# A change to a kernel

A Trainium2 kernel in raw Bass. Each change is traced through the code before it is run; then its result is given, and at the end why.

## The inputs

From the reference program:

~~~python
D_MODEL = 1024
BATCH = 1
SEQ = 256
DEPTH = 2
DEC_BATCH = 8
DEC_SEQ = 1
PAST_LEN = 2048
PAGE_SIZE = 128
POOL_WIDTH = D_MODEL // 2
LRU_WIDTH = D_MODEL - POOL_WIDTH
MIX_WIDTH = POOL_WIDTH + LRU_WIDTH
IN_WIDTH = POOL_WIDTH + 2 * LRU_WIDTH
POOL_WINDOWS = (2, 4, 8, 16)
N_POOL_GROUPS = len(POOL_WINDOWS)
POOL_GROUP_DIM = POOL_WIDTH // N_POOL_GROUPS
POOL_BUF = max(POOL_WINDOWS) - 1
N_LRU_HEADS = 8
LRU_HEAD_DIM = LRU_WIDTH // N_LRU_HEADS
CONV_WIDTH = 4
LRU_C = 8.0
D_FF = 128 * int(round(8 * D_MODEL / 3 / 128))
N_MOD = 9
ALPHA = (2 * DEPTH) ** 0.25
BETA = (8 * DEPTH) ** -0.25
LN_EPS = 1e-5
kernel_name = "hybrid_pool_rglru_macaron_deepnorm_step"
_drawn_inputs = setup_inputs
def setup_inputs(seed: int = 0) -> dict:
    key = jax.random.key(seed)
    ks = jax.random.split(key, 32)
    f32 = jnp.float32
    n = lambda k, s, sc: jax.random.normal(k, s, f32) * sc
    u = jax.random.uniform(ks[20], (DEPTH, LRU_WIDTH), f32, 0.9, 0.999)
    s = u ** (1.0 / LRU_C)
    lam = jnp.log(s) - jnp.log1p(-s)
    return {
        "x_prompt": n(ks[0], (BATCH, SEQ, D_MODEL), 1.0),
        "x_sample": n(ks[1], (DEC_BATCH, DEC_SEQ, D_MODEL), 1.0),
        "state_pool": n(ks[2], (DEPTH, DEC_BATCH, POOL_BUF, POOL_WIDTH), 1.0),
        "state_conv": n(ks[3], (DEPTH, DEC_BATCH, CONV_WIDTH - 1, LRU_WIDTH), 1.0),
        "state_rglru": n(ks[4], (DEPTH, DEC_BATCH, LRU_WIDTH), 0.5),
        "c_prompt": n(ks[5], (BATCH, D_MODEL), 1.0),
        "c_sample": n(ks[6], (DEC_BATCH, D_MODEL), 1.0),
        "w_ada": n(ks[7], (DEPTH, D_MODEL, N_MOD * D_MODEL), 0.1 * D_MODEL ** -0.5),
        "b_ada": n(ks[8], (DEPTH, N_MOD * D_MODEL), 0.01),
        "ffn1_wgu": n(ks[9], (DEPTH, D_MODEL, 2 * D_FF), D_MODEL ** -0.5),
        "ffn1_wdown": n(ks[10], (DEPTH, D_FF, D_MODEL), BETA * D_FF ** -0.5),
        "w_in": n(ks[11], (DEPTH, D_MODEL, IN_WIDTH), D_MODEL ** -0.5),
        "w_out": n(ks[12], (DEPTH, MIX_WIDTH, D_MODEL), BETA * MIX_WIDTH ** -0.5),
        "w_pool": n(ks[13], (DEPTH, N_POOL_GROUPS, POOL_GROUP_DIM, POOL_GROUP_DIM), POOL_GROUP_DIM ** -0.5),
        "pool_scale": 1.0 + n(ks[14], (DEPTH, POOL_WIDTH), 0.1),
        "conv_w": n(ks[15], (DEPTH, CONV_WIDTH, LRU_WIDTH), CONV_WIDTH ** -0.5),
        "conv_b": n(ks[16], (DEPTH, LRU_WIDTH), 0.01),
        "w_rg_a": n(ks[17], (DEPTH, N_LRU_HEADS, LRU_HEAD_DIM, LRU_HEAD_DIM), LRU_HEAD_DIM ** -0.5),
        "b_rg_a": n(ks[18], (DEPTH, LRU_WIDTH), 0.01),
        "w_rg_x": n(ks[19], (DEPTH, N_LRU_HEADS, LRU_HEAD_DIM, LRU_HEAD_DIM), LRU_HEAD_DIM ** -0.5),
        "b_rg_x": n(ks[21], (DEPTH, LRU_WIDTH), 0.01),
        "lru_lambda": lam,
        "ffn2_wgu": n(ks[22], (DEPTH, D_MODEL, 2 * D_FF), D_MODEL ** -0.5),
        "ffn2_wdown": n(ks[23], (DEPTH, D_FF, D_MODEL), BETA * D_FF ** -0.5),
        "ln_g": 1.0 + n(ks[24], (DEPTH, 3, D_MODEL), 0.02),
        "ln_b": n(ks[25], (DEPTH, 3, D_MODEL), 0.02),
    }
def setup_inputs(seed=0):
    import zlib
    import numpy as np
    out = dict(_drawn_inputs(seed))
    spreads = {}
    factors = {'b_rg_a': 26.194, 'b_rg_x': 8.0}
    for name, (base, spread) in spreads.items():
        noise = np.random.default_rng([zlib.crc32(name.encode()), seed]).standard_normal(out[name].shape)
        drawn = base * np.exp(spread * noise) if base else spread * noise
        out[name] = __import__('jax').numpy.asarray(drawn.astype(out[name].dtype))
    for name, factor in factors.items():
        out[name] = (out[name] * factor).astype(out[name].dtype)
    return out
~~~

## The kernel

This version passes the check below. Parts that the changes do not touch are left out, as marked.

~~~python
from contextlib import ExitStack
import concourse.bass as bass
from concourse import mybir
from concourse.alu_op_type import AluOpType as ALU
ACT = mybir.ActivationFunctionType
F32 = mybir.dt.float32
F32R = mybir.dt.float32r
AX_X = mybir.AxisListType.X
P = 128
SLOTS = 3
ADA_SLOTS = 4
WINDOWS = (2, 4, 8, 16)
# ... lines 13 to 23 left out
def trunk(nc: bass.Bass, x_prompt, x_sample, state_pool, state_conv, state_rglru, c_prompt, c_sample,
# ... lines 25 to 27 left out
    DEPTH, D, _ = w_in.shape
# ... lines 29 to 31 left out
    DT = D // P
    FT = ffn1_wdown.shape[1] // P
    WT = pool_scale.shape[1] // P
    BUF = state_pool.shape[2]
    CW = conv_w.shape[1]
    NMOD = w_ada.shape[2] // D
    HD = w_rg_a.shape[2]
    C = 1 + B
    ALPHA = (2 * DEPTH) ** 0.25
    EPS = 1e-5 / ALPHA ** 2
    LRU_C = 8.0
    assert (DEPTH, TP, B, DT, FT, WT, CW, HD, BUF) == (2, 256, 8, 8, 21, 4, 4, 64, 15)
    UP_UNITS, DOWN_UNITS, IN_UNITS, OUT_UNITS = FT, 12, 6, 6
    UNITS = 2 * (UP_UNITS + DOWN_UNITS) + IN_UNITS + OUT_UNITS
    UP = (0, UP_UNITS + DOWN_UNITS + IN_UNITS + OUT_UNITS)
    DOWN = (UP[0] + UP_UNITS, UP[1] + UP_UNITS)
    IN = DOWN[0] + DOWN_UNITS
    OUT = IN + IN_UNITS
    ALL_UNITS = DEPTH * UNITS
    OUT_PLAN = [(0, 2, 0), (2, 3, 0), (5, 3, 0), (0, 2, 1), (2, 3, 1), (5, 3, 1)]
    def width(g):
        u = g % UNITS
        if OUT <= u < UP[1]:
            return 4 * OUT_PLAN[u - OUT][1] * P
        if DOWN[0] <= u < IN or u >= DOWN[1]:
            return 14 * P
        return 16 * P
    S1, SC1, G1, S2, SC2, G2, S3, SC3, G3 = range(NMOD)
# ... lines 60 to 72 stand in the diff
        LOAD_BEHIND[a] = (first + 6, first + 6 + apart)
    BEHIND = {}
    for a, units in LOAD_BEHIND.items():
        for h, u in enumerate(units):
            BEHIND.setdefault(u, []).append((a, h))
    N_PARAM = 17
    N_ROWS = 12
    STATS = 3 * DEPTH
    MODS = 3 * DT + 2
    HIGHS = 3 * (DT + 1) + 2
    with ExitStack() as ctx:
        def sb(name, shape, dt=F32, c=ctx):
            return c.enter_context(nc.sbuf_tensor(name, shape, dt))
        def sem(name):
            return ctx.enter_context(nc.semaphore(name))
        raw = sb("raw", [P, SLOTS, 16 * P])
        w_hi = sb("w_hi", [P, SLOTS, 16 * P], F32R)
        w_lo = sb("w_lo", [P, SLOTS, 16 * P], F32R)
        ada_raw = sb("ada_raw", [P, ADA_SLOTS, DT // 2, D // 2])
        x = sb("x", [P, DT, T])
# ... lines 93 to 96 left out
        m_lo = sb("m_lo", [P, DT, T], F32R)
        with ExitStack() as c1:
            h_hi = sb("h_hi", [P, FT, T], F32R, c1)
            h_lo = sb("h_lo", [P, FT, T], F32R, c1)
        with ExitStack() as c2:
            win_a = sb("win_a", [P, WT, BUF + T], c=c2)
            win_b = sb("win_b", [P, WT, BUF + T], c=c2)
            up = sb("up", [P, WT, BUF + T], c=c2)
            ul = sb("ul", [P, WT, CW - 1 + T], c=c2)
            xc = sb("xc", [P, WT, T], c=c2)
            rg = sb("rg", [P, WT, T], c=c2)
            ig = sb("ig", [P, WT, T], c=c2)
            av = sb("av", [P, WT, T], c=c2)
            tt = sb("tt", [P, WT, T], c=c2)
            hs = sb("hs", [P, WT, T], c=c2)
        with ExitStack() as c3:
            sq = sb("sq", [P, DT, T], c=c3)
        with ExitStack() as c4:
            x_rows = sb("x_rows", [P, TP // P, D], c=c4)
            xs_rows = sb("xs_rows", [B, D], c=c4)
            c_rows = sb("c_rows", [C, D], c=c4)
            ys_rows = sb("ys_rows", [B, D], c=c4)
            sb("below_rows", [P, 2 * FT * T - 5 * D - DEPTH * (2 * P + 2 * WT * P)], c=c4)
            p_rows = [sb(f"p_rows{l}", [P, P], c=c4) for l in range(DEPTH)]
            q_rows = [sb(f"q_rows{l}", [P, P], c=c4) for l in range(DEPTH)]
            st_rows = [sb(f"st_rows{l}", [P, WT * P], c=c4) for l in range(DEPTH)]
            r_rows = [sb(f"r_rows{l}", [32, WT * P], c=c4) for l in range(DEPTH)]
        sb("region_h", [P, 2 * FT * T])
        gate_act = sb("gate_act", [P, T])
        h_full = sb("h_full", [P, T])
        zsum = sb("zsum", [P, T])
        rstd = sb("rstd", [P, T])
        part = sb("part", [P, HALVES, P])
        coef = sb("coef", [P, 2, DT, C])
        spare = sb("spare", [P, 1])
        mod = sb("mod", [P, NMOD, DT, C])
        cT = sb("cT", [P, DT, 32])
        ident = sb("ident", [P, P])
        mean_w = sb("mean_w", [P, P])
        shift_w = sb("shift_w", [P, P])
        eps = sb("eps", [P, 1])
        stmp = sb("stmp", [P, DT, B])
        inv_head = sb("inv_head", [P, WT, 16])
        s_rows = sb("s_rows", [P, WT * P])
        pT = sb("pT", [P, DEPTH, NMOD * DT + 6 * DT])
        qT = sb("qT", [P, DEPTH, 9 * WT])
        sp = sb("sp", [P, 10, WT])
        us = sb("us", [P, DEPTH, WT, B, BUF + 1])
        uls = sb("uls", [P, DEPTH, WT, B, CW])
        prod = sb("prod", [P, WT, B, CW])
        small = sb("small", [P, WT, B])
        h0 = sb("h0", [P, DEPTH, WT, B])
# ... lines 149 to 154 left out
        def bias_mod(l):
            return pT[:, l, 0:NMOD * DT].rearrange("p (v m) -> p v m", v=NMOD)
        def ln_g_of(l, i):
            return pT[:, l, (NMOD + i) * DT:(NMOD + i + 1) * DT]
        def ln_b_of(l, i):
            return pT[:, l, (NMOD + 3 + i) * DT:(NMOD + 4 + i) * DT]
# ... lines 161 to 168 left out
        param_landed = [sem(f"param_landed{l}") for l in range(DEPTH)]
# ... lines 170 to 180 left out
        evicted = sem("evicted")
# ... lines 182 to 184 left out
        h_hi_done = sem("h_hi_done")
        h_ready = sem("h_ready")
# ... lines 187 to 193 left out
        mod_read = sem("mod_read")
        prep_out = sem("prep_out")
        prep_read = sem("prep_read")
# ... lines 197 to 243 left out
        ada_view = w_ada.rearrange("l (s k p) (v h d) -> l v h s p k d", s=2, p=P, v=NMOD, h=HALVES)
        def ready(eng, g):
            eng.wait_ge(lo_split, g + 1)
        block = ctx.enter_context(nc.Block())
        @block.sync
        def _(sync):
            def load_unit(g):
                l, u, slot = g // UNITS, g % UNITS, g % SLOTS
                if g >= SLOTS:
                    ready(sync, g - SLOTS)
# ... lines 254 to 276 left out
            def load_ada(a, chunks):
                for c in chunks:
                    if a:
                        sync.wait_ge(ada_used, (a - 1) * CHUNKS + c + 1)
                    sync.dma_start(ada_raw[:, c], ada_view[a // NMOD, a % NMOD, c // 2, c % 2])\
# ... lines 282 to 298 left out
        def _(pool):
# ... lines 300 to 313 left out
            def load(l, dst, src):
                pool.dma_start(dst, src).then_inc(param_landed[l], 16)
            def load_rows(l):
                lw = lambda a: a[l].rearrange("(r c) -> r c", c=P)
                nb, nl = NMOD * DT, 3 * DT
                load(l, p_rows[l][0:nb, :], lw(b_ada))
                load(l, p_rows[l][nb:nb + nl, :], ln_g[l].rearrange("i (r c) -> (i r) c", c=P))
                load(l, p_rows[l][nb + nl:nb + 2 * nl, :], ln_b[l].rearrange("i (r c) -> (i r) c", c=P))
                load(l, q_rows[l][0:WT, :], lw(pool_scale))
                load(l, q_rows[l][WT:5 * WT, :], conv_w[l].rearrange("k (r c) -> (k r) c", c=P))
                for i, a in ((5, conv_b), (6, b_rg_a), (7, b_rg_x), (8, lru_lambda)):
                    load(l, q_rows[l][i * WT:(i + 1) * WT, :], lw(a))
                load(l, st_rows[l][0:B * BUF, :], state_pool[l].rearrange("b t d -> (b t) d"))
                load(l, r_rows[l][0:B * (CW - 1), :], state_conv[l].rearrange("b t d -> (b t) d"))
                load(l, r_rows[l][24:24 + B, :], state_rglru[l])
            def load_heads(l):
                load(l, wp[:], w_pool[l].rearrange("g c d -> c g d"))
                for k, a in enumerate((w_rg_a, w_rg_x)):
                    for e in range(2):
                        heads = a[l].rearrange("(m e) i j -> e i m j", e=2)[e]
# ... lines 334 to 339 stand in the diff
                pool.dma_start(conv_sample[l, :, 0:CW - 2], state_conv[l, :, 1:CW - 1]).then_inc(stored, 16)
            def finish_x(l, i):
                n = l * 3 + i
                pool.wait_ge(rstd_ready, n + 1)
                ready(pool, l * UNITS + (IN, UP[1], UNITS)[i] + 2)
                for m in range(DT):
                    pool.wait_ge(less_mean, n * DT + m + 1)
                    pool.tensor_tensor(x[:, m], z[:, m], rstd[:], ALU.mult).then_inc(x_scaled, 1)
                    pool.wait_ge(x_scaled, n * DT + m + 1)
                    pool.tensor_scalar(x[:, m], x[:, m], ln_g_of(l, i)[:, m:m + 1], ln_b_of(l, i)[:, m:m + 1],
                                       ALU.mult, ALU.add).then_inc(x_ready, 1)
            for l in range(DEPTH):
                finish_x(l, 0)
                if l + 1 < DEPTH:
                    pool.wait_ge(gate_mm, 2 * WT)
                    pool.wait_ge(pool_mm, WT)
                    load_heads(l + 1)
                finish_x(l, 1)
                pool.wait_ge(rows_ready, l + 1)
                a = BUF + B
# ... lines 360 to 364 left out
                if l + 1 < DEPTH:
                    finish_x(l, 2)
            pool.wait_ge(stored, DEPTH * 2 * 16)
            pool.wait_ge(rows_stored, DEPTH * 6 * 16)
        N_CONSTS = 7 + WT + sum(w - 1 for w in WINDOWS)
        @block.tensor
        def _(pe):
# ... lines 372 to 377 left out
            t.then_inc(init_out, 1)
            pe.wait_ge(x_landed, 32)
            for m in range(DT):
                b = bank[1 + m % 4]
                if m >= 4:
                    pe.wait_ge(init_read, m - 2)
                for a in range(TP // P):
                    transpose_rows(b[:, a * P:(a + 1) * P], x_rows[:, a, m * P:(m + 1) * P])
                transpose_rows(b[:, TP:T], xs_rows[:, m * P:(m + 1) * P]).then_inc(init_out, 1)
            pe.wait_ge(init_read, 1 + DT)
            def product(out, hi, lo, r_hi, r_lo, start, stop, done=None):
                pe.matmul(out, hi, r_hi, start=start, stop=False)
                pe.matmul(out, hi, r_lo, start=False, stop=False)
                mm = pe.matmul(out, lo, r_hi, start=False, stop=stop)
                if stop and done is not None:
                    mm.then_inc(done, 1)
                return mm
            def weight(slot, i):
                return w_hi[:, slot, i * P:(i + 1) * P], w_lo[:, slot, i * P:(i + 1) * P]
            def stat(out, w, src, start, stop):
# ... lines 398 to 403 stand in the diff
                for k in range(DT):
                    c = 2 * h + k // 4
                    if k % 4 == 0:
                        pe.wait_ge(ada_landed[c], (a + 1) * 16)
                    for g in range(4):
                        mm = pe.matmul(b[32 * g:32 * g + 32, 0:P], cT[:, k, :],
                                       ada_raw[:, c, k % 4, g * P:(g + 1) * P], start=k == 0, stop=k == DT - 1,
                                       tile_position=(0, 32 * g))
                    if k % 4 == 3:
                        mm.then_inc(ada_used, 1)
            def ada_turn(a, h):
                pe.wait_ge(part_ready, a * HALVES + h + 1)
                b = bank[ADA_BANK[a][2 + h]]
                mm = pe.transpose(b[:, (h + 1) * P:(h + 2) * P], part[:, h], ident[:])
                if h:
                    mm.then_inc(mod_out, 1)
                elif a == 1:
                    mm.then_inc(half_out, 1)
            def ada_turns(a):
                ada_turn(a, 0)
                ada_turn(a, 1)
            def beside(g):
                if g in FIRST_HALF:
                    ada_part(FIRST_HALF[g], 0)
                if g - 1 in FIRST_HALF:
                    ada_part(FIRST_HALF[g - 1], 1)
                if g - 2 in FIRST_HALF:
                    ada_turns(FIRST_HALF[g - 2])
# ... lines 432 to 434 left out
            def prepare(l, b0, b1):
                for m in range(WT):
                    transpose_rows(b0[:, m * 120:(m + 1) * 120], st_rows[l][0:B * BUF, m * P:(m + 1) * P])
                for m in range(WT):
                    transpose_rows(b1[:, m * 32:(m + 1) * 32], r_rows[l][:, m * P:(m + 1) * P])
                transpose_rows(b1[:, 128:248], p_rows[l][0:120, :])
                transpose_rows(b1[:, 248:284], q_rows[l][0:36, :]).then_inc(prep_out, 1)
            def up_phase(l, f, together, vector):
                g0 = l * UNITS + UP[f]
                for j in range(together):
                    ready(pe, g0 + j)
                for k in range(DT):
                    pe.wait_ge(m_ready, l * MODS + f * (DT + 2 + DT) + k + 1)
                    for j in range(together):
                        product(bank[2 * j][:, 0:T], *weight((g0 + j) % SLOTS, k), m_hi[:, k], m_lo[:, k],
                                k == 0, k == DT - 1, gate_done)
                        product(bank[2 * j + 1][:, 0:T], *weight((g0 + j) % SLOTS, DT + k), m_hi[:, k], m_lo[:, k],
                                k == 0, k == DT - 1, units_done)
                if vector is not None:
                    ada_turns(vector)
                for n in range(together, UP_UNITS):
                    g, turn = g0 + n, (2 * l + f) * FT + n
                    b = 2 * (n % 3)
                    ready(pe, g)
                    if n >= 3:
                        pe.wait_ge(gate_read, turn - 2)
                    for k in range(DT):
                        product(bank[b][:, 0:T], *weight(g % SLOTS, k), m_hi[:, k], m_lo[:, k],
                                k == 0, k == DT - 1, gate_done)
                    if n >= 3:
                        pe.wait_ge(up_read, turn - 2)
# ... lines 466 to 473 stand in the diff
                n = l * 3 + 2 * f
                h0_turn = (2 * l + f) * FT
                for pair in range(4):
                    for third in range(3):
                        g = l * UNITS + DOWN[f] + 3 * pair + third
                        ready(pe, g)
                        pe.wait_ge(h_ready, h0_turn + 7 * (third + 1))
                        if third == 0:
                            if pair < 2:
                                pe.wait_ge(up_read, h0_turn + FT - 2 + pair)
                            else:
                                pe.wait_ge(evicted, n * DT + 2 * (pair - 1))
                        for i in range(2):
                            if pair == 3 and third == 2 and i == 1:
                                pe.wait_ge(sums_ready, 2 * l + f + 1)
                                stat(bank[MEAN], mean_w, zsum[:], True, False)
                                stat(bank[VAR], mean_w, sqs[:, 0], True, False)
                            for k in range(7):
                                mm = product(bank[2 * (pair % 2) + i][:, 0:T], *weight(g % SLOTS, 2 * k + i),
                                             h_hi[:, 7 * third + k], h_lo[:, 7 * third + k],
# ... lines 494 to 501 left out
            def ffn_stats(l, f):
                n, s = l * 3 + 2 * f, l * 14 + f * 9
                pe.wait_ge(evicted, n * DT + 7)
# ... lines 505 to 507 left out
                pe.wait_ge(evicted, n * DT + 8)
# ... lines 509 to 511 left out
            def mixer_stats(l):
                n, s = l * 3 + 1, l * 14 + 5
                pe.wait_ge(evicted, n * DT + 6)
                stat(bank[MEAN], mean_w, zsum[:], True, False)
                stat(bank[MEAN], mean_w, z[:, 5], False, False)
                pe.wait_ge(evicted, n * DT + 7)
                stat(bank[MEAN], mean_w, z[:, 6], False, False)
                pe.wait_ge(evicted, n * DT + 8)
# ... lines 520 to 533 left out
            def mixer(l, vector):
                g0 = l * UNITS + IN
                ready(pe, g0)
                ready(pe, g0 + 1)
# ... lines 538 to 544 left out
                ada_turns(vector)
                for u in range(2, IN_UNITS):
                    if u == 5:
                        pe.wait_ge(gates_read, l * 2 + 1)
                        pe.wait_ge(param_landed[l], N_PARAM * 16)
                        for i, (kind, m, b) in enumerate(GATES):
                            if i in (0, 4):
                                pe.wait_ge(xc_ready, l * 2 + i // 4 + 1)
                            if i >= 6:
                                pe.wait_ge(sig_done, l * (2 * WT) + i - 3)
                            pe.matmul(bank[b][:, 0:T], wg[:, kind, m, :], xc[:, m, :],
                                      start=True, stop=True).then_inc(gate_mm, 1)
                        pe.wait_ge(sig_done, l * (2 * WT) + 2)
                    ready(pe, g0 + u)
                    if u in (3, 4):
                        pe.wait_ge(up_copied, l * 2 + (u - 2))
                    for i in range(2):
                        for k in range(DT):
                            mm = product(bank[2 * (u % 3) + i][:, 0:T], *weight((g0 + u) % SLOTS, 2 * k + i),
                                         m_hi[:, k], m_lo[:, k], k == 0, k == DT - 1)
                    mm.then_inc(units_done, 1)
                pe.wait_ge(pooled_ready, l + 1)
                pe.wait_ge(sig_done, (l + 1) * (2 * WT))
                for g in range(WT):
# ... lines 569 to 585 stand in the diff
                    for m in range(w):
                        for k in range(4):
                            mm = product(bank[m0 + m][:, 0:T], *weight((g0 + i) % SLOTS, k * w + m),
                                         m_hi[:, 4 * kh + k], m_lo[:, 4 * kh + k],
                                         kh == 0 and k == 0, kh == 1 and k == 3)
# ... lines 591 to 602 stand in the diff
            ada_part(1, 0)
            pe.wait_ge(param_landed[0], N_PARAM * 16)
            prepare(0, bank[0], bank[1])
            ada_turn(1, 0)
            ada_part(1, 1)
            ada_turn(1, 1)
            pe.wait_ge(prep_read, 2)
            up_phase(0, 0, 1, None)
# ... lines 611 to 617 stand in the diff
                mixer_stats(l)
                if l == 0:
                    keep_warm(bank[6], 12)
                else:
                    ada_part(17, 0)
                    ada_part(17, 1)
                    pe.wait_ge(part_ready, VECTORS * HALVES)
                pe.wait_ge(rows_ready, l + 1)
                up_phase(l, 1, 2, 17 if l else None)
                down_phase(l, 1)
                ffn_stats(l, 1)
                if l == 0:
                    ada_part(11, 0)
                    ada_part(11, 1)
                    up_phase(1, 0, 2, 11)
            for m in range(DT):
                pe.wait_ge(final_x, m + 1)
                for a in range(TP // P):
                    c = (2 * (m % 2) + a) * P
                    t = pe.transpose(bank[m // 2][:, c:c + P], x[:, m, a * P:(a + 1) * P], ident[:])
# ... lines 638 to 640 left out
        def _(act):
# ... lines 642 to 655 left out
            def ada_copy(a, h):
                act.wait_ge(ada_used, a * CHUNKS + 2 * h + 2)
                act.activation(part[:, h], bank[ADA_BANK[a][h]][:, 0:P], ACT.Copy).then_inc(part_ready, 1)
            def ada_copies(a):
                ada_copy(a, 0)
                ada_copy(a, 1)
            def beside(g):
                if g in FIRST_HALF:
                    ada_copy(FIRST_HALF[g], 0)
                if g - 1 in FIRST_HALF:
                    ada_copy(FIRST_HALF[g - 1], 1)
            def square(out, src, ready, count):
                act.wait_ge(ready, count)
# ... lines 669 to 711 left out
            def down_phase(l, f):
                k, tiles = (2 * l + f) * 2, (l * 3 + 2 * f) * DT
                for i in range(DOWN_UNITS):
# ... lines 715 to 723 left out
                    if i == 9:
                        square(sqs[:, 4:6], z[:, 4:6], evicted, tiles + 6)
                act.activation(spare[:], eps[:], ACT.Sqrt)
                square(sqs[:, 6], z[:, 6], evicted, tiles + 7)
                square(sqs[:, 7], z[:, 7], evicted, tiles + 8)
                mean_square(l * 3 + 2 * f)
                deviation(l * 3 + 2 * f)
            def mixer(l, vector):
                g0 = l * UNITS + IN
                ada_copies(vector)
# ... lines 734 to 747 left out
                                               ACT.Copy)
                        o.then_inc(gates_read, 1)
                    if i == 4:
                        for n, (kind, m, gate_bank) in enumerate(GATES):
                            act.wait_ge(gate_mm, l * (2 * WT) + n + 1)
                            dst, b = ((rg, q_of(l, BA)), (ig, q_of(l, BX)))[kind]
                            act.activation(dst[:, m], bank[gate_bank][:, 0:T], ACT.Sigmoid,
                                           bias=b[:, m:m + 1]).then_inc(sig_done, 1)
                        act.wait_ge(sig_done, (l + 1) * (2 * WT))
                        for m in range(WT):
                            act.activation(tt[:, m], rg[:, m], ACT.Tanh, scale=c8[:, m:m + 1])\
                               .then_inc(decay_done, 1)
                        for m in range(WT):
                            act.activation(av[:, m], rg[:, m], ACT.Exp, scale=nc8[:, m:m + 1])\
                               .then_inc(decay_done, 1)
                for g in range(WT):
                    act.wait_ge(pool_mm, l * WT + g + 1)
                    act.activation(z[:, g], bank[g][:, 0:T], ACT.Copy, scale=q_of(l, PSC)[:, g:g + 1])\
                       .then_inc(ypool_done, 1)
                act.wait_ge(ypool_done, (l + 1) * WT)
# ... lines 768 to 777 stand in the diff
                split(g0 + 3)
                act.wait_ge(ylru_done, l + 1)
# ... lines 780 to 787 stand in the diff
                act.wait_ge(rows_out, l + 1)
                if l:
                    act.wait_ge(rows_stored, l * 6 * 16)
                act.activation(s_rows[0:96], bank[ROWS][0:96, :], ACT.Copy).then_inc(rows_ready, 1)
                if l:
                    ada_copies(17)
                act.wait_ge(var_out, l * 3 + 2)
                act.activation(rstd[:], bank[VAR][:, 0:T], ACT.Sqrt, bias=eps[:]).then_inc(std_ready, 1)
            ada_copies(0)
            split(0)
            ada_copy(1, 0)
            first_input(0, 0, 4)
            ada_copy(1, 1)
            first_input(1, 4, 4)
            split(1)
            split(2)
            up_phase(0, 0)
            for l in range(DEPTH):
# ... lines 806 to 812 stand in the diff
                down_phase(l, 1)
                if l + 1 < DEPTH:
                    split((l + 1) * UNITS + 2)
                    high(l + 1, 0)
                    ada_copies(11)
                    up_phase(l + 1, 0)
            for m in range(DT):
                act.wait_ge(scaled, 5 * DT + m + 1)
                act.activation(x[:, m], x[:, m], ACT.Identity, bias=ln_b_of(1, 2)[:, m:m + 1]).then_inc(final_x, 1)
            for j in range(2, 4):
                act.wait_ge(fin_out, 2 * j + 2)
                act.activation(x_rows[:, :, 2 * j * P:(2 * j + 2) * P].rearrange("p a (i d) -> p i a d", i=2),
                               bank[j][:].rearrange("p (i a d) -> p i a d", i=2, a=2), ACT.Copy)\
                   .then_inc(fin_copied, 1)
        @block.vector
        def _(dve):
            own = Own(dve, vector_steps)
            dve.wait_ge(consts, N_CONSTS)
            dve.wait_ge(init_out, 1)
            dve.tensor_copy(cT[:, :, 0:C], bank[0][:, 0:DT * C].rearrange("p (m c) -> p m c", c=C))\
               .then_inc(init_read, 1)
# ... lines 834 to 843 left out
            def half_turned(a, h):
                return bank[ADA_BANK[a][2 + h]][:, (h + 1) * P:(h + 2) * P]\
                    .rearrange("p (m c) -> p m c", c=32)[:, :, 0:C]
            def bias(a, m0, n):
                return bias_mod(a // NMOD)[:, a % NMOD, m0:m0 + n].unsqueeze(2).broadcast_to([P, n, C])
            def finish_vector(a):
                v = a % NMOD
                dve.wait_ge(mod_out, a + 1)
                if a == 1:
                    dve.tensor_tensor(mod[:, v, 4:8], half_turned(a, 1), bias(a, 4, 4), ALU.add).then_inc(mod_read, 1)
                else:
                    both = bank[ADA_BANK[a][2]][:, P:3 * P].rearrange("p (m c) -> p m c", c=32)[:, :, 0:C]
                    dve.tensor_tensor(mod[:, v], both, bias(a, 0, DT), ALU.add).then_inc(mod_read, 1)
                if v in (G1, G2, G3):
                    factor = (1.0 if v == G2 else 0.5) / ALPHA
                    dve.wait_ge(mod_read, a + 1)
                    own.did(dve.tensor_scalar(mod[:, v], mod[:, v], factor, factor, ALU.mult, ALU.add))
            def beside(g):
                if g - 2 in FIRST_HALF:
                    finish_vector(FIRST_HALF[g - 2])
            def coefficients(l, i):
                shift, scale = ((S1, SC1), (S2, SC2), (S3, SC3))[i]
                norm = (l, i - 1) if i else (l - 1, 2)
                g, b = (a.unsqueeze(2).broadcast_to([P, DT, C]) for a in (ln_g_of(*norm), ln_b_of(*norm)))
                dve.wait_ge(mod_read, l * NMOD + scale + 1)
# ... lines 869 to 965 left out
                own.did(dve.tensor_scalar(scales, scales, 1.0, None, ALU.add))
                own.did(dve.tensor_copy(qT[:, l], b1[:, 248:284]))
            def take_states(l, b0, b1):
                turned = b1[:, 0:WT * 32].rearrange("p (m r) -> p m r", r=32)
                for m in range(WT):
                    own.did(dve.tensor_copy(uls[:, l, m, :, 0:CW - 1],
                                            turned[:, m, 0:B * (CW - 1)].rearrange("p (b t) -> p b t", b=B)))
                dve.tensor_copy(h0[:, l], turned[:, :, 24:24 + B]).then_inc(prep_read, 1)
                for m in range(WT):
                    o = dve.tensor_copy(us[:, l, m, :, 0:BUF],
                                        b0[:, m * B * BUF:(m + 1) * B * BUF].rearrange("p (b t) -> p b t", b=B))
                    if m < WT - 1:
                        own.did(o)
                    else:
                        o.then_inc(prep_read, 1)
            def up_phase(l, f):
                for n in range(UP_UNITS):
                    g, turn = l * UNITS + UP[f] + n, (2 * l + f) * FT + n
                    if n:
                        split(g + 2)
# ... lines 986 to 992 stand in the diff
                    dve.wait_ge(gate_read, turn + 1)
                    dve.wait_ge(h_ready, turn)
                    dve.tensor_tensor(h_full[:], gate_act[:], bank[2 * (n % 3) + 1][:, 0:T], ALU.mult)\
                       .then_inc(up_read, 1)
                    dve.wait_ge(h_hi_done, turn + 1)
                    dve.tensor_tensor(h_lo[:, n], h_full[:], h_hi[:, n].bitcast(F32), ALU.subtract)\
                       .then_inc(h_ready, 1)
            def down_phase(l, f):
                gate, k, n, s = (G1, G3)[f], 2 * l + f, l * 3 + 2 * f, l * 14 + f * 9
                nxt = (l, 1) if f == 0 else (l + 1, 0)
                for i in range(DOWN_UNITS):
                    g = l * UNITS + DOWN[f] + i
                    split(g + 2)
                    beside(g - 1)
                    if i == 0 and f == 0:
                        negative_lambda(l)
                    if i == 3 and f == 0:
                        softplus(l)
                    if i == 2:
                        dve.wait_ge(units_done, g + 1)
                        if l or f:
                            dve.wait_ge(x_ready, n * DT)
                        residual([(0, 0), (1, 1)], gate, x, evicted)
                        dve.wait_ge(evicted, n * DT + 2)
                        own.did(dve.tensor_tensor(zsum[:], z[:, 0], z[:, 1], ALU.add))
                    if i == 5:
                        dve.wait_ge(units_done, g + 1)
                        residual([(2, 2), (3, 3)], gate, x, evicted)
                        dve.wait_ge(evicted, n * DT + 4)
# ... lines 1022 to 1030 left out
                    if i == 8:
                        dve.wait_ge(units_done, g + 1)
                        residual([(4, 0), (5, 1)], gate, z, evicted)
                        dve.wait_ge(evicted, n * DT + 6)
                        own.did(dve.tensor_tensor(zsum[:], z[:, 4], z[:, 5], ALU.add))
                    if i == 9 and (f == 0 or l + 1 < DEPTH):
# ... lines 1037 to 1043 left out
                residual([(6, 2)], gate, z, evicted)
                dve.wait_ge(units_done, l * UNITS + DOWN[f] + DOWN_UNITS)
                residual([(7, 3)], gate, z, evicted)
# ... lines 1047 to 1055 left out
            def mixer(l, vector):
# ... lines 1057 to 1126 left out
                finish_vector(vector)
                window_sums()
                windows()
                g0 = l * UNITS + OUT
                split(g0)
                first = highs(l, 3)
                dve.wait_ge(sig_done, (l + 1) * (2 * WT))
                own.did(dve.tensor_tensor(ig[:], ig[:], xc[:], ALU.mult))
                dve.wait_ge(decay_done, (l + 1) * (2 * WT))
                own.then(dve.tensor_tensor(rg[:], av[:], av[:], ALU.mult))
                dve.scalar_tensor_tensor(tt[:], rg[:], 1.0, tt[:], ALU.add, ALU.mult).then_inc(ratio_ready, 1)
                own.did(dve.tensor_tensor(hs[:, :, TP:T], av[:, :, TP:T], h0[:, l], ALU.mult))
                dve.wait_ge(m_hi_done, first + 1)
                dve.tensor_tensor(m_lo[:, 0:WT], z[:, 0:WT], m_hi[:, 0:WT].bitcast(F32), ALU.subtract)\
                   .then_inc(m_ready, 1)
                split(g0 + 1)
                dve.wait_ge(root_done, l + 1)
                own.then(dve.tensor_tensor(ig[:], ig[:], rg[:], ALU.mult))
                for m in range(WT):
                    own.did(dve.tensor_tensor_scan(hs[:, m, 0:TP], av[:, m, 0:TP], ig[:, m, 0:TP], 0.0,
# ... lines 1147 to 1153 stand in the diff
                split(g0 + 3)
                dve.wait_ge(m_hi_done, first + 2)
                dve.tensor_tensor(m_lo[:, WT:], z[:, WT:], m_hi[:, WT:].bitcast(F32), ALU.subtract)\
                   .then_inc(m_ready, 1)
                split(g0 + 4)
                split(g0 + 5)
                tiles_done = l * 7 + 1
                dve.wait_ge(tile_done, tiles_done + 1)
                residual([(0, 0)], G2, x, evicted)
                dve.wait_ge(units_done, g0 + 4)
                residual([(1, 1)], G2, x, evicted)
                n = l * 3 + 1
                dve.wait_ge(evicted, n * DT + 2)
                own.did(dve.tensor_tensor(zsum[:], z[:, 0], z[:, 1], ALU.add))
                split(g0 + 6)
                for m in (2, 3, 4, 5, 6, 7):
                    if m in (4, 7):
                        dve.wait_ge(units_done, g0 + (5 if m == 4 else 6))
                    else:
                        tiles_done += 1
                        dve.wait_ge(tile_done, tiles_done + 1)
                    residual([(m, m)], G2, x, evicted)
                    if m < 5:
                        dve.wait_ge(evicted, n * DT + m + 1)
                        own.wait()
                        own.did(dve.tensor_tensor(zsum[:], zsum[:], z[:, m], ALU.add))
                dve.wait_ge(mean_out, n + 1)
                dve.wait_ge(evicted, (n + 1) * DT)
# ... lines 1182 to 1189 stand in the diff
            split(0)
            take_parameters(0, bank[0], bank[1])
            own.wait()
            finish_vector(0)
            dve.wait_ge(half_out, 1)
            own.did(dve.tensor_tensor(mod[:, SC1, 0:4], half_turned(1, 0), bias(1, 0, 4), ALU.add))
            dve.wait_ge(mod_read, 1)
            first_coefficients(0, 4)
            first_samples(0, 0, 4)
            take_states(0, bank[0], bank[1])
            first_lows(0, 4)
            finish_vector(1)
            dve.wait_ge(mod_read, 2)
            first_coefficients(4, 4)
            first_samples(1, 4, 4)
            first_lows(4, 4)
            split(1)
            split(2)
            up_phase(0, 0)
            for l in range(DEPTH):
                down_phase(l, 0)
# ... lines 1211 to 1217 stand in the diff
                down_phase(l, 1)
                variance(l, 2)
                if l + 1 < DEPTH:
                    normalise(l, 2, (2, 4, 6))
                    split((l + 1) * UNITS + 2)
                    up_phase(l + 1, 0)
            n = STATS - 1
            dve.wait_ge(std_ready, n + 1)
            dve.reciprocal(rstd[:], rstd[:]).then_inc(rstd_ready, 1)
            dve.wait_ge(rstd_ready, n + 1)
            for m in range(DT):
                if m in (2, 4, 6):
                    subtract_mean(m)
                    dve.wait_ge(less_mean, n * DT + m + 2)
                dve.scalar_tensor_tensor(x[:, m], z[:, m], ln_g_of(1, 2)[:, m:m + 1], rstd[:], ALU.mult, ALU.mult)\
                   .then_inc(scaled, 1)
            for j in range(2):
                dve.wait_ge(fin_out, 2 * j + 2)
                dve.tensor_copy(x_rows[:, :, 2 * j * P:(2 * j + 2) * P].rearrange("p a (i d) -> p i a d", i=2),
                                bank[j][:].rearrange("p (i a d) -> p i a d", i=2, a=2)).then_inc(fin_read, 1)
# ... lines 1238 to 1243 left out
def kernel(**inputs):
# ... lines 1245 to 1255 left out
    for name in _INS:
        a = _np.ascontiguousarray(inputs[name])
        arrays[f"in_{name}_dram"] = a
        args.append(nc.dram_tensor(f"in_{name}_dram", a.shape, _mybir.dt.from_np(a.dtype), kind="ExternalInput").ap())
    for i, shape in enumerate(outs):
        args.append(nc.dram_tensor(f"out_{i}_dram", shape, _mybir.dt.float32, kind="ExternalOutput").ap())
# ... lines 1262 to 1264 left out
~~~

## The check

Each version is built for the chip and then run in the instruction-level simulator with its race detector on. The run must end, and the outputs must be finite and agree with the reference within bounds. A version can fail by a data race, a semaphore race, a deadlock, NaN or inf, wrong values, a read of memory that it has not written, or a refusal by the build. The simulator fills memory that was never written with NaN and refuses most reads of bytes that still belong to an earlier tile.

## Change 1, to the kernel above

~~~diff
--- before.py
+++ after.py
@@ -60,13 +60,13 @@
     CHUNKS = 4
     HALVES = 2
     VECTORS = DEPTH * NMOD
-    AFTER = {2: (8, 1), 3: (15, 1), 4: (24, 1), 5: (32, 0), 6: (38, 0), 7: (43, 0), 8: (54, 1), 9: (62, 1),
-             10: (71, 1), 11: (77, 0), 12: (89, 1), 13: (96, 1), 14: (104, 1), 15: (110, 0), 16: (116, 0),
+    AFTER = {2: (7, 1), 3: (14, 1), 4: (20, 1), 5: (26, 1), 6: (32, 0), 7: (38, 0), 8: (52, 1), 9: (60, 1),
+             10: (68, 1), 11: (77, 0), 12: (85, 1), 13: (92, 1), 14: (98, 1), 15: (104, 1), 16: (110, 0),
              17: (122, 0)}
     FIRST_HALF = {AFTER[a][0]: a for a in AFTER if AFTER[a][1]}
     ADA_BANK = {a: (6, 7, 6, 6) for a in range(VECTORS)}
     ADA_BANK[0], ADA_BANK[1] = (6, 7, 3, 3), (6, 7, 6, 5)
-    ADA_BANK[7], ADA_BANK[17] = (0, 1, 0, 0), (0, 1, 6, 6)
+    ADA_BANK[17] = (0, 1, 6, 6)
     LOAD_BEHIND = {2: (4, 5)}
     for a in range(3, VECTORS):
         first, apart = AFTER[a - 1]
@@ -334,6 +334,7 @@
                         load(l, wg[HD * e:HD * (e + 1), k, :, HD * e:HD * (e + 1)], heads)
             load_rows(0)
             load_heads(0)
+            ready(pool, 3)
             load_rows(1)
             for l in range(DEPTH):
                 pool.dma_start(pool_sample[l, :, 0:BUF - 1], state_pool[l, :, 1:BUF]).then_inc(stored, 16)
@@ -398,6 +399,8 @@
                 return pe.matmul(out[:, 0:T], w[:], src, start=start, stop=stop)
             def ada_part(a, h):
                 b = bank[ADA_BANK[a][h]]
+                if a == 3:
+                    pe.wait_ge(prep_read, 4)
                 if a > 1:
                     pe.wait_ge(mod_read, a)
                     pe.wait_ge(part_ready, a * HALVES + h - 1)
@@ -466,8 +469,9 @@
                     for k in range(DT):
                         product(bank[b + 1][:, 0:T], *weight(g % SLOTS, DT + k), m_hi[:, k], m_lo[:, k],
                                 k == 0, k == DT - 1, units_done)
-                    if l == 0 and f == 0 and n == 2:
+                    if l == 0 and f == 0 and n == 11:
                         pe.wait_ge(param_landed[1], N_ROWS * 16)
+                        pe.wait_ge(mod_read, 3)
                         prepare(1, bank[6], bank[7])
                     beside(g)
             def down_phase(l, f):
@@ -569,17 +573,17 @@
                     pe.matmul(bank[g][:, 0:T], wp[:, g, :], z[:, g, :], start=True, stop=True)\
                       .then_inc(pool_mm, 1)
                 gap = vector + 1
-                ada_part(gap, 0)
-                ada_part(gap, 1)
+                if l == 0:
+                    ada_part(gap, 0)
+                    ada_part(gap, 1)
                 g0 = l * UNITS + OUT
-                n = l * 3 + 1
                 pe.wait_ge(ypool_done, l * WT + WT)
                 pe.wait_ge(gates_read, l * 2 + 2)
                 for i, (m0, w, kh) in enumerate(OUT_PLAN):
                     ready(pe, g0 + i)
-                    if i == 1:
+                    if i == 1 and l == 0:
                         ada_turns(gap)
-                    if i == 2:
+                    if i == 2 and l == 0:
                         pe.wait_ge(mod_read, gap + 1)
                     if i % 3 == 0:
                         pe.wait_ge(m_ready, l * MODS + 2 * DT + kh + 1)
@@ -591,12 +595,6 @@
                         if kh and m < w - 1:
                             mm.then_inc(tile_done, 1)
                     mm.then_inc(units_done, 1)
-                    if i == 4 and l == 0:
-                        pe.wait_ge(evicted, n * DT + 2)
-                        ada_part(gap + 1, 0)
-                        ada_part(gap + 1, 1)
-                if l == 0:
-                    ada_turns(gap + 1)
             ada_part(0, 0)
             ada_part(0, 1)
             ada_turns(0)
@@ -611,7 +609,7 @@
             for l in range(DEPTH):
                 down_phase(l, 0)
                 ffn_stats(l, 0)
-                vector = l * NMOD + (G2 if l == 0 else S3)
+                vector = l * NMOD + (S3, SC3)[l]
                 ada_part(vector, 0)
                 ada_part(vector, 1)
                 mixer(l, vector)
@@ -768,10 +766,10 @@
                 act.activation(m_hi[:, 0:WT], z[:, 0:WT], ACT.Copy).then_inc(m_hi_done, 1)
                 g0 = l * UNITS + OUT
                 split(g0 + 1)
-                ada_copy(vector + 1, 0)
+                if l == 0:
+                    ada_copies(vector + 1)
                 act.wait_ge(ratio_ready, l + 1)
                 act.activation(rg[:], tt[:], ACT.Sqrt).then_inc(root_done, 1)
-                ada_copy(vector + 1, 1)
                 split(g0 + 2)
                 act.wait_ge(gates_read, l * 2 + 2)
                 act.activation(z[:, WT:], z[:, WT:], ACT.Gelu_apprx_tanh).then_inc(gelu_done, 1)
@@ -780,8 +778,6 @@
                 act.activation(m_hi[:, WT:], z[:, WT:], ACT.Copy).then_inc(m_hi_done, 1)
                 for i in range(2, OUT_UNITS):
                     split(g0 + i + 2)
-                if l == 0:
-                    ada_copies(vector + 2)
                 act.activation(spare[:], eps[:], ACT.Sqrt)
                 for a in range(0, DT, 2):
                     square(sq[:, a:a + 2], z[:, a:a + 2], less_mean, (l * 3 + 1) * DT + a + 2)
@@ -806,7 +802,7 @@
                 down_phase(l, 0)
                 split(l * UNITS + IN + 2)
                 high(l, 1)
-                mixer(l, l * NMOD + (G2 if l == 0 else S3))
+                mixer(l, l * NMOD + (S3, SC3)[l])
                 split(l * UNITS + UP[1] + 2)
                 high(l, 2)
                 up_phase(l, 1)
@@ -986,7 +982,7 @@
                     beside(g - 1)
                     if l and n == 3:
                         finish_vector(17 if f else 11)
-                    if (l, f, n) == (0, 0, 4):
+                    if (l, f, n) == (0, 0, 12):
                         take_parameters(1, bank[6], bank[7])
                         take_states(1, bank[6], bank[7])
                     dve.wait_ge(units_done, g + 1)
@@ -1147,7 +1143,8 @@
                                                    ALU.mult, ALU.add))
                 own.then(dve.tensor_tensor(hs[:, :, TP:T], hs[:, :, TP:T], ig[:, :, TP:T], ALU.add))
                 own.wait()
-                finish_vector(vector + 1)
+                if l == 0:
+                    finish_vector(vector + 1)
                 split(g0 + 2)
                 dve.wait_ge(gelu_done, l + 1)
                 dve.tensor_tensor(z[:, WT:], z[:, WT:], hs[:], ALU.mult).then_inc(ylru_done, 1)
@@ -1182,8 +1179,6 @@
                 for a in range(0, DT, 2):
                     dve.tensor_tensor(z[:, a:a + 2], z[:, a:a + 2], wide(bank[MEAN][:, 0:T], 2), ALU.subtract)\
                        .then_inc(less_mean, 2)
-                if l == 0:
-                    finish_vector(vector + 2)
                 coefficients(l, 2)
                 split(g0 + 7)
                 dve.wait_ge(less_mean, (n + 1) * DT)
@@ -1211,7 +1206,7 @@
                 variance(l, 0)
                 normalise(l, 0, (2, 4, 6))
                 split(l * UNITS + IN + 2)
-                mixer(l, l * NMOD + (G2 if l == 0 else S3))
+                mixer(l, l * NMOD + (S3, SC3)[l])
                 normalise(l, 1, ())
                 split(l * UNITS + UP[1] + 2)
                 up_phase(l, 1)
~~~

### Trace

1. Hunks in order.
- H1: `AFTER` moves vectors 2 to 16 earlier. `FIRST_HALF` becomes {7:2, 14:3, 20:4, 26:5, 52:8, 60:9, 68:10, 85:12, 92:13, 98:14, 104:15}. `ADA_BANK[7]` becomes (6,7,6,6). `LOAD_BEHIND` follows `AFTER`.
- H2: Pool runs `ready(pool, 3)` (`lo_split` >= 4) before `load_rows(1)`; touches `param_landed[1]`, `p_rows1`, `q_rows1`, `st_rows1`, `r_rows1`.
- H3: `ada_part(3, h)` waits `prep_read` >= 4.
- H4: `prepare(1, bank[6], bank[7])` moves from n=2 to n=11, behind `mod_read` >= 3.
- H5: PE `gap` parts, turns and `mod_read` wait for l=0 only.
- H6: PE `gap + 1` block removed, with its `evicted` wait.
- H7: mixer vector becomes 6 (l=0) and 16 (l=1).
- H8, H9, H10: ACT copies follow suit.
- H11: DVE `take_parameters(1)`, `take_states(1)` move from n=4 to n=12.
- H12, H13, H14: DVE `finish_vector` calls follow suit.

2. Constants. UNITS = 2*33+12 = 78, UP = (0,45), DOWN = (21,66), IN = 33, OUT = 39. Is the vector order still ascending, as the counters `mod_out`, `mod_read`, `part_ready` and `ada_used` need? PE order: 0, 1, then 2@7, 3@14, 4@20, 5@26 (turns at 28), 6 before the mixer, 7 as gap, 8@52, 9@60, 10@68, 11, 12@85, 13@92, 14@98, 15@104, 16 before mixer 1, 17. All 18 appear once. ACT and DVE follow the same table and the same `l == 0` guards. That vector 5 now runs in the down phase needs `beside` there; vector 4 at 24 needed it before, and the PE call is in lines left out.

3. Use before finish. G1 (2) is finished at DVE unit 10 and first used at down i=2. S2/SC2 (3, 4) are finished at DVE units 17 and 23; `coefficients` at i=9 waits `mod_read` >= 5. G2 (5) is finished at DVE unit 29, long before the OUT residuals. `coefficients(0, 2)` waits `mod_read` >= 8, given by `finish_vector(7)` in the mixer. In layer 1, vector 12 overwrites `mod[S2]` at unit 88 and vector 14 overwrites G2 at unit 101, both after the layer 0 uses on the same DVE queue. No stale value.

4. Loads. `LOAD_BEHIND[a] = AFTER[a-1] + 6`, with sync waiting `ada_used` >= (a-1)*4+c+1. Vector 3 loads behind 13, 14 and is used at 14, 15. Vector 4 loads behind 20, 21 and is used after units 20, 21. Vector 5 loads behind 26, 27, vector 6 behind 32, 33 and vector 7 behind 38, 38. `load_unit(g)` needs only `ready(g-3)`, so sync passes unit 21 while PE is near unit 16 to 18; vector 3 is used up by unit 15. Vector 6 is used after unit 32, and load 33 needs only `lo_split` >= 31. Vector 7's load waits on vector 6's use (before IN), and unit 39 behind it is needed later. Vector 17 behind 116 likewise. Sync can block at vector 3's load (behind 13) until PE uses vector 2 at units 7, 8, which needs no later load. No cycle in the printed lines.

5. Banks 6 and 7 around `prepare(1)`. Vector 2 parts: bank 6 at unit 7, bank 7 at unit 8; turns into bank 6 at unit 9. At n=11 PE waits `mod_read` >= 3, which is DVE's read of bank 6 in `finish_vector(2)`. That read follows `mod_out` >= 3, which follows `part_ready` >= 6, the ACT copy out of bank 7. Both banks are free. DVE reaches `finish_vector(2)` at n=10 without needing PE unit 11. Afterwards `ada_part(3)` at unit 14 waits `prep_read` >= 4; `take_states` increments once after the b1 reads and once after the b0 reads, two per layer. DVE at n=12 needs only `prep_out`, issued after unit 11 (the wait is in lines left out). Closed by H3 and H4.

6. Gap vector 7 in banks 6, 7, 6, 6. `ada_part(7)` waits `mod_read` >= 7 and follows `sig_done` >= 8, so gate banks are read. `ada_turns(7)` at i=1 writes bank 6; OUT unit i=2 writes banks 5, 6, 7 after `mod_read` >= gap+1 = 8. For l=1 no gap exists, and vector 16's reading of bank 6 must precede unit i=2: `finish_vector(16)` comes before `m_ready`, which PE awaits at i=0. The removed `evicted` >= n*DT+2 wait guarded banks 0, 1 for the removed parts only. In layer 1 `ada_part(17)` on banks 0, 1 follows `mixer_stats`, which waits `evicted` for all 8 tiles. Vector 5 uses banks 6, 7 at units 26 to 28; in the printed lines of the down phase `stat` starts at pair 3, third 2 (unit 32), after `evicted` >= 4 at unit 30 and `sums_ready`, both later on DVE than `finish_vector(5)` at unit 29 only if `sums_ready` follows i=8; its line is left out, and `zsum` from i=8 suggests it does.

7. H2, aliasing. Scopes c1 and c4 start at the same offset. `h_hi` spans 0 to 5544 floats, `h_lo` 5544 to 11088 (FT*T = 21*264). c4: four row tensors take 5*1024 = 5120; `below_rows` = 11088-5120-2560 = 3408, ending at 8528. Then `p_rows0` 8528, `p_rows1` 8656, `q_rows0` 8784, `q_rows1` 8912, `st_rows0` 9040, `st_rows1` 9552, `r_rows0` 10064, `r_rows1` 10576 to 11088. `h_lo[:, n]` covers 5544+264n upward. n=11 is 8448 to 8712, which overlaps `p_rows1` at 8656 to 8712. n=12 is 8712 to 8976, overlapping the rest of `p_rows1` and `q_rows1`.

8. Who orders `h_lo[:, 11]` against `prepare(1)`? PE issues at n=11 the products with `units_done` reaching 12, and only then `transpose_rows(b1[:, 128:248], p_rows[l][0:120, :])`, ninth of ten transposes. DVE at n=11 waits `units_done` >= 12, `gate_read`, `h_ready`, then `h_hi_done` >= 12, and writes `h_lo[:, 11]`. None of these depends on `prep_out`; DVE meets `prep_out` only at n=12, in `take_parameters(1)`, after the n=11 write. ACT's `h_hi_done` derives from `up_read`, also independent of the transposes. In the other direction PE waits `param_landed[1]` and `mod_read` >= 3, neither of which follows the DVE write. So a DVE write to floats 8656 to 8712 and a PE read of `p_rows1` columns 0 to 55 are unordered. With the old n=2 and the read-back at n=4, every `h_lo` write from n=11 came after `prep_out`.

9. The DMA into `p_rows1` is unordered against that same DVE write as well: `param_landed[1]` is awaited by PE after `units_done` 12 is issued, not by DVE. n=12 onward is safe, as it follows the `prep_out` wait. `ready(pool, 3)` itself is met early, as `split(3)` runs at DVE n=1, and creates no cycle.

10. Weighing. Vector order, loads and PSUM banks close. The unordered pair in steps 8 and 9 exists on every schedule as a missing ordering, whichever access lands first. Should PE be delayed by `param_landed[1]`, the DVE write lands first and the transpose could read bytes last written as `h_lo`; the late DMA write would then also be unordered with the DVE write. The forecast is a data race in SBUF between `h_lo[:, 11]` and `p_rows1` at unit 11 of layer 0.

Verdict before the run: it fails with a data race (chance of passing: 5 in 100).

### Result

The version failed with a data race.

~~~text
RaceCondition: Single-core race (core 0)
WRITE(h_lo) without proper synchronization with prior op READ(p_rows1) which is PE instruction #825, but this WRITE is only synchronized with PE instructions through #816.
Prior Instruction I-1831 :  PE Matmult out=[dt.float32@bank7_set+128:[[512, 128], [1, 120]]] in=[dt.float32@ident_set:[[128, 120], [1, 120]], dt.float32@p_rows1_set:[[128, 120], [1, 128]]] start_tensor_calc=True stop_tensor_calc=True is_transpose=True tile_size=(128, 128) tile_position=(0, 0) 
Current Instruction I-11394 : DVE TensorTensor wait:S[h_hi_done]>=12 out=[dt.float32r@h_lo_set+2904:[[5544, 128], [1, 264]]] in=[dt.float32@h_full_set:[[264, 128], [1, 264]], dt.float32@h_hi_set+2904:[[5544, 128], [1, 264]]] op=AluOpType.subtract  update:S[h_ready]++1
~~~

## Trying a fix

Step 8 found this fault. `h_lo_set+2904` is `h_lo[:, 11]`, and PE #825 is the transpose reading `p_rows1`; the write is ordered only through #816. A repair must put `prep_out` before that write, so both the preparation and its DVE consumption move one unit earlier.

~~~diff
--- before.py
+++ after.py
@@ -470,5 +470,5 @@
                         product(bank[b + 1][:, 0:T], *weight(g % SLOTS, DT + k), m_hi[:, k], m_lo[:, k],
                                 k == 0, k == DT - 1, units_done)
-                    if l == 0 and f == 0 and n == 11:
+                    if l == 0 and f == 0 and n == 10:
                         pe.wait_ge(param_landed[1], N_ROWS * 16)
                         pe.wait_ge(mod_read, 3)
@@ -983,5 +983,5 @@
                     if l and n == 3:
                         finish_vector(17 if f else 11)
-                    if (l, f, n) == (0, 0, 12):
+                    if (l, f, n) == (0, 0, 11):
                         take_parameters(1, bank[6], bank[7])
                         take_states(1, bank[6], bank[7])
~~~

DVE now meets `prep_out` before writing `h_lo[:, 11]`; that also orders the DMA. Unit 10 writes floats 8184 to 8448, below `p_rows1` at 8656. PE's wait for `mod_read` >= 3 is met at DVE n=10 before its `units_done` wait, and PE turned vector 2 at unit 9, so no cycle appears. The remaining risk is a fault in the rescheduled later vectors or in left-out lines, which the first race hid; a pass is likely. Chance of passing: 87 in 100.

The patched version passed the check.

The pass bears out the forecast in the simulator; the patched version was not run on a chip. It cures the fault by order, giving up one unit of `prepare(1, ...)`'s postponement. "A repair must put `prep_out` before that write" is too strict. With only PE's `prepare(1, ...)` moved to `n == 10`, its transposes stand before the products that raise `units_done` to 12, and DVE waits for that count before it writes `h_lo[:, 11]`. Moving `p_rows1` off those bytes would also end the overlap. "So both" overstates too: `n == 11` on DVE alone would also order it. `take_parameters`' wait is left out; neither hunk was tested alone.

## Why change 1 failed

The rule comes from the message: a write must be ordered after an earlier read of the same bytes. Before the change, `take_parameters(1, ...)` at `n` = 4 put DVE behind those transposes.

The Trainium skill, "Trainium Architecture — The Big Picture", calls unsynchronized access by two engines to the same memory a real hazard, so a chip could transpose `h_lo` bytes as layer 1 parameters (not run).

The trace in hindsight. The forecast was right. Steps 7 and 8 decided it, by the overlap of the two ranges and by the missing `prep_out` wait.

Step 1 is false in "moves vectors 2 to 16 earlier": vector 11 stays at `(77, 0)`. Step 6 is false in "both later on DVE than `finish_vector(5)` at unit 29": `evicted` reaches 4 at `i == 5`, unit 26, which is earlier. That `stat` can be ordered by `sums_ready`, left out, or by `ready(pe, g)` at unit 32, if DVE's `split(32)` at `i == 9`, which follows `finish_vector(5)`, raises `lo_split`; the patched version keeps those lines and shows no race there in the simulator.

Steps 2 to 6, 8 and 9 leaned on left-out lines (`beside` in PE's down phase, `coefficients` at i=9, `load_unit`, the `prep_out` wait, `h_hi_done`). The patched version shows no race on step 9's DMA either.

To carry over. When a change delays the last read of a tensor whose scope shares SBUF with another, compute the offsets, find the first loop trip that writes those bytes, and check that that trip's write is ordered after the read: between two engines, as here, by a wait on the read itself or on something that is itself ordered after it. The same check is due when a change brings such a write forward.
